# A change to a kernel

A Trainium2 kernel in raw Bass. Each change is traced through the code before it is run; then its result is given, and at the end why.

## The inputs

From the reference program:

~~~python
D_MODEL = 1024
BATCH = 1
SEQ = 512
DEPTH = 2
N_MIXERS = 2
EPS = 1e-6
NEG_INF = -1e30
HG_HEADS = 8
HG_DK = 128
HG_DV = D_MODEL // HG_HEADS
HG_CHUNK = 64
NSA_HEADS = 16
NSA_KV = 4
NSA_GROUP = NSA_HEADS // NSA_KV
NSA_HD = D_MODEL // NSA_HEADS
CMP_LEN = 32
CMP_STRIDE = 16
SEL_LEN = 64
SEL_TOPK = 16
WINDOW = 512
Q_BLOCK = 32
FORCED_SCORE = 1e4
D_FF = 2816
CONV_W = 3
DEPTH_2 = 1
FFN_RES_WEIGHT = 0.5
CONV_DIM = D_MODEL
CONV_K = 3
GLA_HEADS = 4
GLA_DK = D_MODEL // 2 // GLA_HEADS
GLA_DV = D_MODEL // GLA_HEADS
GLA_QK = GLA_HEADS * GLA_DK
GLA_V = GLA_HEADS * GLA_DV
GATE_RANK = 16
GATE_TAU = 16.0
CHUNK = 64
IN_SIZES = (CONV_DIM, CONV_DIM, CONV_DIM, GLA_QK, GLA_QK, GLA_V, GATE_RANK, GLA_V, D_MODEL, D_MODEL)
IN_COLS = sum(IN_SIZES)
SPLIT_POINTS = tuple(int(s) for s in np.cumsum(IN_SIZES)[:-1])
_drawn_inputs = setup_inputs
def setup_inputs(seed=0):
    out = dict(first_inputs(seed))
    for name, value in second_inputs(seed + 1).items():
        if name != "x":
            out[name + "_2"] = value
    return out
def setup_inputs(seed=0):
    import zlib
    import numpy as np
    out = dict(_drawn_inputs(seed))
    spreads = {}
    factors = {'norm_mix': 4.277,
     'norm_ffn': 4.864,
     'hg_gnorm': 8.0,
     'nsa_cmp_pe': 4.323,
     'ffn_conv_b': 7.454,
     'norm_ffn1_g_2': 5.104,
     'norm_mix_g_2': 2.9,
     'gate_b_2': 4.664,
     'gla_norm_g_2': 96.659,
     'norm_ffn2_g_2': 36.008,
     'final_norm_g_2': 20.286}
    for name, (base, spread) in spreads.items():
        noise = np.random.default_rng([zlib.crc32(name.encode()), seed]).standard_normal(out[name].shape)
        drawn = base * np.exp(spread * noise) if base else spread * noise
        out[name] = __import__('jax').numpy.asarray(drawn.astype(out[name].dtype))
    for name, factor in factors.items():
        out[name] = (out[name] * factor).astype(out[name].dtype)
    return out
~~~

## The kernel

This version passes the check below. Parts that the changes do not touch are left out, as marked.

~~~python
import numpy as np
import concourse.bass as bass
from concourse import mybir
from contextlib import ExitStack
ALU = mybir.AluOpType
ACT = mybir.ActivationFunctionType
F32 = mybir.dt.float32
F32R = mybir.dt.float32r
U32 = mybir.dt.uint32
AX = mybir.AxisListType
P = 128
T = 512
# ... lines 13 to 22 left out
CHUNK = 64
NCHUNK = T // CHUNK
NSA_HEADS, NSA_GROUPS, HD = 16, 4, 64
CMP_LEN, CMP_STRIDE = 32, 16
NCMP = (T - CMP_LEN) // CMP_STRIDE + 1
# ... lines 28 to 32 left out
COLS = {}
# ... lines 34 to 52 left out
    def up(self, *key):
        self.count += 1
        self.points[key] = self.count
        return self.sem
# ... lines 57 to 65 left out
    def wait_ge(self, sem, value):
        if value > self.seen.get(sem.name, 0):
            self.seen[sem.name] = value
            self.eng.wait_ge(sem, value)
# ... lines 70 to 86 left out
def stream_plan():
    ada = [[("a", "ada", (l, g, kp), UNIT) for g in range(12) for kp in range(4)] for l in range(2)]
    def fm(name, tiles):
        return [("w", name, (n,), UNIT) for n in tiles]
# ... lines 91 to 95 left out
            out += extra[e:want]
            e = want
        return out
    def tm(name, groups):
        return [("w", name, (g, kp), UNIT) for g in groups for kp in range(4)]
    def down(name):
        return [("w", name, (n, k0), min(8, FT - k0) * P) for n in range(KT) for k0 in range(0, FT, 8)]
    def up(name):
        return fm(name, [t for j in range(FT) for t in (j, FT + j)])
    heads = [u for h in range(8) for name in ("hg_f", "hg_q", "hg_g") for u in fm(name, [h])]
    values = tm("hg_v", range(2))
    plan = ada[0][:16] + values[:4]
# ... lines 108 to 115 stand in the diff
    plan += fm("b_conv", [8 * s + i for i in range(8) for s in (1, 2, 0)])
    for i in range(8):
        plan += fm("b_ga", [i]) + fm("b_out_conv", [i])
    plan += fm("b_glr", [0])
    for h in range(4):
        plan += tm("b_v", [h // 2]) if h % 2 == 0 else []
        plan += fm("b_k", [h]) + fm("b_q", [h]) + fm("b_r", [2 * h, 2 * h + 1])
    for i in range(8):
        plan += fm("b_gb", [i]) + fm("b_out_gla", [i])
    plan += fm("b_o", range(8)) + up("bup2") + down("bdown2")
    return plan
PLACE = {0: 0, 1: 512, 3: 896, 2: 1024}
BANK_TILES, BANK_WIDTH = ((0,), (1, 3), (2,)), (512, 512, 256)
OFF_Q = [0, 128, 384, 768]
NSA_STEPS = [(pair, half, 4 * (2 * (pair // 4) + half) + pair % 4) for pair in range(8) for half in range(2)]
K_CHUNKS = [(k0, min(8, FT - k0)) for k0 in range(0, FT, 8)]
def build(nc, dram):
    plan = stream_plan()
    units = [u for u, entry in enumerate(plan) if entry[0] == "w"]
    n_w = len(units)
    with ExitStack() as ctx:
# ... lines 137 to 143 left out
        filled = mark("psum_filled")
# ... lines 145 to 149 left out
        nsa_act, nsa_vec, nsa_pool = mark("nsa_act"), mark("nsa_vec"), mark("nsa_pool")
# ... lines 151 to 199 left out
        def col(name, i=0, n=1):
            a, _ = COLS[name]
            return cols[:, a + i:a + i + n]
        place, emptied = {}, {}
        def bank(*key):
            return psum[place.get(key, 0)]
        def src_of(u):
            kind, name, index, n = plan[u]
# ... lines 208 to 229 left out
        hg_v = hg_take("v_tm", [P, 4, D])
# ... lines 231 to 243 left out
        class Gated:
            def __init__(self, tag, base, dv, block):
# ... lines 246 to 248 left out
                def take(name, shape, dt=F32):
                    size = int(np.prod(shape[1:])) * 4
                    t = at(f"{tag}_{name}", o[0], shape, dt)
                    o[0] += (size + 31) // 32 * 32
                    return t
# ... lines 254 to 285 left out
        v_tm = nsa_take("v", [P, 4, 8, HD])
# ... lines 287 to 289 left out
        kv_c = at("nsa_kv_c", shared, [P, 2, 4, T])
        cw1 = at("nsa_cw1", shared + 16 * KB, [P, 2, 16, HD])
        nsa_q = [nsa_take(f"q{i}", [P, T], F32R) for i in range(3)]
        bias_h = ada_acc
        dist = nsa_take("dist", [P, T])
        pc_t = nsa_take("pc_t", [P, T])
# ... lines 296 to 299 left out
        cw2 = nsa_take("cmp_w2", [HD, 2, HD])
        z = nsa_take("z", [HD, 2, 4, NCMP])
        pe_bias = nsa_take("pe_bias", [HD, 2])
        kc_hi = nsa_take("kc_hi", [P, 4, NC2], F32R)
        kc_lo = nsa_take("kc_lo", [P, 4, NC2], F32R)
        vc = nsa_take("vc", [NCMP, 4, HD])
# ... lines 306 to 329 left out
        first_of = {}
        for n, u in enumerate(units):
            first_of.setdefault(plan[u][1], n)
# ... lines 333 to 346 left out
        def tensor_program(e):
            w = Queue(e)
            walk = Walk()
            G, S, O = Ring(range(4)), Ring(range(4, 7)), Ring([7])
            holder = {}
            rest, mod_ring = [None], [S]
# ... lines 353 to 360 left out
            def fold(keep=0):
                while len(walk.sums) > keep:
                    l, g, a = walk.sums.pop(0)
                    begun = (l, g, 1) in ON_TENSOR
                    out = bank("mod", l, g)[:, 4:8] if begun else open_bank(mod_ring[0], "mod", l, g)
                    w.wait_ge(*ada_added(l, g, 3))
                    w.wait_ge(*constants("ones"))
                    for i in range(4):
                        m = e.matmul(out[:, i:i + 1], ada_acc[a][:, i * P:(i + 1) * P], ones[:, 0:1], start=True, stop=True)
                    m.then_inc(filled.up("mod", l, g), 1)
# ... lines 371 to 373 left out
            def step():
                kind, name, index, n = plan[walk.u]
# ... lines 376 to 379 left out
                elif index[2] == 0:
                    fold(keep=1)
# ... lines 382 to 384 left out
            def part_of_mod(u, l, g, kp):
# ... lines 386 to 388 left out
                for i in range(4):
                    for j in range(2):
                        m = e.matmul(out[:, i:i + 1], staged[u][:, j * T + i * P:j * T + (i + 1) * P],
                                     c_act[:, 2 * kp + j:2 * kp + j + 1], start=j == 0, stop=j == 1)
                m.then_inc(filled.up("mod_part", l, g, kp), 1)
            def take(*names):
                q = walk.taken
                follow(q + (len(names) if rest[0] is not None else 4))
                for i, n in enumerate(names):
                    assert plan[units[q + i]][1:3] == n, (plan[units[q + i]], n)
                walk.taken += len(names)
                return list(range(q, q + len(names)))
            def follow_ahead(n):
                for _ in range(2):
# ... lines 403 to 405 left out
            def multiply(outs, qs, tokens, src, ready, k0, nk, first, last, keys, between=None, w0=0):
                for i in range(nk):
                    k = k0 + i
                    ws = slice((w0 + i) * P, (w0 + i + 1) * P)
                    if between is not None and i == between[0]:
                        between[1]()
                    for out, q, key in zip(outs, qs, keys):
# ... lines 413 to 415 left out
                        x_hi, x_lo = (t[:, tokens] for t in src(k))
# ... lines 417 to 439 left out
            def products(norm, names, src=None, ready=None, folds=True):
                qs = take(*((n, (i,)) for n, i in names))
                outs = [open_bank(G, n, i) for n, i in names]
                if src is not None:
                    multiply(outs, qs, FULL, src, ready, 0, KT, True, True, names)
                elif rest[0] is not None:
                    rest[0] = None
                    firsts = [(*n, "half") for n in names]
                    multiply(outs, qs, HALVES[0], rows(h_hi, h_lo), h_made(norm, 0), 0, KT, True, True, firsts,
                             (1, lambda: means(norm, 1)))
                    follow_ahead(len(names))
                    multiply(outs, qs, HALVES[1], rows(h_hi, h_lo), h_made(norm, 1), 0, KT, True, True, names)
                    filled.also("h_read", norm)
                else:
                    between = None
                    if late_norm[0] is not None:
                        late_norm[0] = None
                        between = (4, lambda: means(norm, 2))
                    multiply(outs, qs, FULL, rows(h_hi, h_lo), h_made(norm, 1), 0, KT, True, True, names, between)
                    filled.also("h_read", norm)
                if folds:
                    fold()
            def token_products(norm, name, group):
                outs = [open_bank(G, name, group, tok) for tok in range(4)]
                for kp in range(4):
                    q, = take((name, (group, kp)))
                    hi, lo = w_hi[q % SPLIT_SLOTS], w_lo[q % SPLIT_SLOTS]
                    w.wait_ge(*weights_lo(q))
                    for tok in range(4):
                        c = slice(tok * P, (tok + 1) * P)
                        if kp == 0 and tok == 2 and rest[0] is not None:
                            rest[0] = None
                            means(norm, 1)
                            follow_ahead(1)
                        for j in range(2):
                            k = 2 * kp + j
                            ws = slice(j * T, (j + 1) * T)
                            w.wait_ge(*norm_vec("h", norm, k, 0 if tok < 2 else 1))
                            e.matmul(outs[tok], h_hi[:, k, c], hi[:, ws], start=k == 0, stop=False)
                            e.matmul(outs[tok], h_hi[:, k, c], lo[:, ws], start=False, stop=False)
                            m = e.matmul(outs[tok], h_lo[:, k, c], hi[:, ws], start=False, stop=k == KT - 1)
                        if kp == 3 or tok == 3:
                            m.then_inc(filled.up(name, group, tok) if kp == 3 else filled.up("part", q), 1)
                    filled.also("unit", q)
                    filled.also("h_read", norm)
                    fold()
            def add_to_x(s, src, ready, begin=0):
# ... lines 487 to 491 left out
                for n in range(begin, full):
                    out = open_bank(G, s.name, n)
                    for k0, nk in s.chunks:
                        q, = unit(n, (k0, nk))
                        whole = k0 + nk == end
                        multiply([out], [q], FULL, src, ready, k0, nk, k0 == 0, whole, [(s.name, n) if whole else ("part", q)])
                        fold()
# ... lines 499 to 503 left out
                for k0, nk in s.chunks[:-2]:
                    q, = unit(n, (k0, nk))
                    for half in range(2):
                        multiply([outs[half]], [q], HALVES[half], src, ready, k0, nk, k0 == 0, False, [("part", q)])
                    fold()
                late = s.chunks[-2:]
                qs = unit(n, *late)
                for half in range(2):
                    for i, ((k0, nk), q) in enumerate(zip(late, qs)):
                        whole = i == len(late) - 1
                        between = (4, lambda: means(s.norm, 0)) if half == 1 and i == 0 else None
                        multiply([outs[half]], [q], HALVES[half], src, ready, k0, nk, k0 == 0, whole,
                                 [(s.name, n, half) if whole else ("part", q)], between)
                rest[0] = s.norm
                if s.norm == LAST_NORM:
                    means(s.norm, 1)
            def ffn(f):
                up, down, conv, norm = FFNS[f]
                for j in range(FT):
                    products(norm, [(up, j), (up, FT + j)])
# ... lines 524 to 567 left out
            while walk.u < 17:
                step()
                if walk.u in (4, 8):
                    fold()
# ... lines 572 to 578 left out
            fold()
# ... lines 580 to 583 left out
            def hg_product(name, h, folds=False):
# ... lines 585 to 588 left out
                if folds:
                    fold()
# ... lines 591 to 650 left out
            fold()
            mod_ring[0] = S
            hg_mean_of_squares(6)
            hg_scores(7)
            out_part(1, 0, 6)
            hg_states(7)
            out_part(2, 0, 6)
            hg_output(7)
            outs.append(open_bank(G, "hg_out", 3))
            out_part(3, 0, 6)
            hg_mean_of_squares(7)
            for n in range(4):
                out_part(n, 6, 1)
            for n in range(4):
# ... lines 665 to 670 stand in the diff
            out = open_bank(G, "nsa_gate", 0)[0:48, :]
            w.wait_ge(*weights_lo(q))
            for k in range(KT):
                ws = slice(48 * k, 48 * k + 48)
                e.matmul(out, hi[:, ws], h_hi[:, k, :], start=k == 0, stop=False)
                e.matmul(out, hi[:, ws], h_lo[:, k, :], start=False, stop=False)
# ... lines 677 to 690 stand in the diff
            for kv in range(2):
                for l in range(16):
                    m = e.matmul(out[0:HD, kv:kv + 1], cw1[:, kv, l, :], col("pe", 16 * kv + l), start=l == 0, stop=l == 15)
            m.then_inc(filled.up("pe"), 1)
            out = open_bank(S, "cmp")
            w.wait_ge(*nsa_act("kv_c", 3))
            w.wait_ge(*nsa_vec("kv_c", 3))
            for kv in range(2):
                to = out[0:HD, 4 * NCMP * kv:4 * NCMP * (kv + 1)].rearrange("p (g n) -> p g n", g=4)
                for l in range(16):
                    tokens = kv_c[:, kv, :, l:l + CMP_STRIDE * (NCMP - 1) + 1:CMP_STRIDE]
                    m = e.matmul(to, cw1[:, kv, l, :], tokens, start=l == 0, stop=l == 15)
            m.then_inc(filled.up("cmp"), 1)
            products(2, [("nsa_kv", 4)])
            out = open_bank(S, "kc")
            w.wait_ge(*nsa_act("z", 1))
            e.matmul(out[0:HD, 0:4 * NCMP], cw2[:, 0, :], z[:, 0, :, :].rearrange("p g n -> p (g n)"),
                     start=True, stop=True).then_inc(filled.up("kc"), 1)
            out = open_bank(S, "vc")
            for g in range(4):
                m = e.matmul(out[0:NCMP, HD * g:HD * g + HD], z[:, 1, g, :], cw2[:, 1, :], start=True, stop=True)
            m.then_inc(filled.up("vc"), 1)
            for i in (6, 5, 7):
                products(2, [("nsa_kv", i)])
            G3, HQ = Ring(range(3)), Ring([3])
            q_unit, q_out = [None], [None]
            def query_part(pair, k0, nk):
                if k0 == 0:
                    q_unit[0], = take(("nsa_q", (pair,)))
                    q_out[0] = open_bank(HQ, "nsa_q", pair)
                last = k0 + nk == KT
                multiply([q_out[0]], [q_unit[0]], FULL, rows(h_hi, h_lo), h_made(2, 1), k0, nk, k0 == 0, last,
                         [("nsa_q", pair) if last else ("part", q_unit[0], k0)], w0=k0)
                if last:
                    filled.also("h_read", 2)
            def compressed_scores(n):
# ... lines 727 to 730 left out
                for i in range(4):
                    to = out[:, NC2 * i:NC2 * (i + 1)]
                    lhs = nsa_q[n % 3][:, i * P:(i + 1) * P]
# ... lines 734 to 736 left out
            def branch_scores(n, br, i):
                pair, par, _ = NSA_STEPS[n]
                keys, wd = k2[pair // 4], (i + 1) * P
                out = open_bank(S, "s", n, br, i)
                lhs = nsa_q[n % 3][:, i * P:(i + 1) * P]
# ... lines 742 to 764 left out
            def branch_values(n, br):
# ... lines 766 to 771 left out
                for b, tiles in enumerate(BANK_TILES):
                    w.wait_ge(*nsa_act("pt", n, br, b))
                    for j in tiles:
                        wd, a = T - j * P, PLACE[j]
                        m = e.matmul(out[:, j * P:T], v_tm[:, j, 4 * br + g, :], probs_t[br][:, a:a + wd], start=br == 0 and j == 0,
                                     stop=br == 1 and j == 2)
                    m.then_inc(filled.up("val", n, br, b), 1)
            def compressed_values(n):
                w.wait_ge(*nsa_act("pc_t", n))
                w.wait_ge(*nsa_act("vc"))
                e.matmul(head_rows(n), vc[:, NSA_STEPS[n][2] // 4, :], pc_t[0:NCMP, :], start=False,
# ... lines 783 to 837 left out
            for i in range(8):
                products(5, [("b_conv", 8 + i)])
                products(5, [("b_conv", 16 + i)])
                products(5, [("b_conv", i)])
            for i in range(8):
                products(5, [("b_ga", i)])
                products(5, [("b_out_conv", i)], rows(c_hi, c_lo), lambda k: conv_vec("c", k))
            products(5, [("b_glr", 0)])
# ... lines 846 to 861 left out
            for h in range(6):
# ... lines 863 to 872 left out
                if h < 4:
                    products(5, [("b_k", h)])
# ... lines 875 to 879 left out
                if h < 4:
                    products(5, [("b_q", h)])
                if busy:
                    gla_states(late)
                for i in range(2):
                    if h < 4:
                        products(5, [("b_r", 2 * h + i)])
                    if busy:
                        gla_output(late, i)
            for i in range(8):
                products(5, [("b_gb", i)])
                products(5, [("b_out_gla", i)], rows(g_hi, g_lo), lambda k: gla.vec("split", k))
# ... lines 892 to 894 left out
        def scalar_program(e):
            w = Queue(e)
            walk = Walk()
            rest, late_norm = [None], [None]
            def step():
                kind, name, index, n = plan[walk.u]
                if kind == "w":
# ... lines 902 to 905 left out
                    e.activation(w_hi[q % SPLIT_SLOTS][:, 0:n], source[:, 0:n], ACT.Copy).then_inc(weights_hi.up(q), 1)
# ... lines 907 to 911 left out
            def take(n=1):
                split_to(walk.taken + (n if rest[0] is not None else 4))
                walk.taken += n
            def square(norm, k, half, tokens, weight=None):
                which = 0 if weight is None else 1
# ... lines 917 to 922 left out
                if weight is None:
# ... lines 924 to 947 left out
            def norm_tiles(norm, tiles, half, during=(), limit=SPLIT_SLOTS):
                tokens = FULL if half == 2 else HALVES[half]
                name, layer, which, two = NORMS[norm]
                for k in tiles:
                    v, hi = hl32[:, k, tokens], h_hi[:, k, tokens]
                    w.wait_ge(*norm_vec("value", norm, k, half))
                    if layer is None:
                        e.activation(hi, v, ACT.Copy).then_inc(norm_act.up("hi", norm, k, half), 1)
# ... lines 956 to 960 left out
            def finish_norm(n):
                norm, rest[0] = rest[0], None
                inverse_rms(norm, 1)
                norm_tiles(norm, range(6, KT), 0)
                norm_tiles(norm, range(KT), 1, during=(3, 5), limit=walk.taken - n + 4)
            def load_log_exp():
                e.preload_act_table_set("natural_log_exp_and_others")
            def gained(norm, k):
                w.wait_ge(*norm_vec("value", norm, k))
                e.activation(h_hi[:, k, :], hl32[:, k, :], ACT.Copy).then_inc(norm_act.up("hi", norm, k), 1)
            def add_to_x(s):
                for n in range(KT if s.norm in LATE else KT - 1):
                    for _ in s.chunks:
                        take()
                    square(s.norm, n, 0, FULL)
                    if s.weight is not None:
# ... lines 977 to 982 left out
                for _ in s.chunks[:-2]:
                    take()
                take(len(s.chunks[-2:]))
                for half in range(2):
# ... lines 987 to 989 left out
                    if s.weight is not None:
                        square(s.norm, KT - 1, half, HALVES[half], s.weight)
                rest[0] = s.norm
# ... lines 993 to 996 left out
            def ffn(f):
                up, down, conv, norm = FFNS[f]
                for j in range(FT):
                    if rest[0] is not None:
                        take(2)
                        finish_norm(2)
                    else:
                        take(2)
                    if late_norm[0] is not None:
# ... lines 1006 to 1008 left out
                    w.wait_ge(*ffn_vec("scaled" if conv is None else "conv", f, j))
                    e.activation(s, s, ACT.Silu).then_inc(ffn_act.up("silu", f, j), 1)
                    w.wait_ge(*ffn_vec("product", f, j))
                    e.activation(mid_hi[:, j, :], s, ACT.Copy).then_inc(ffn_act.up("mid", f, j), 1)
                load_log_exp()
                add_to_x(down)
            def keys_copy(s, h):
                w.wait_ge(*filled(s.tag, "kst", h))
                e.activation(s.kst[:, :, :].rearrange("p a b -> p (a b)"), bank(s.tag, "kst", h),
                             ACT.Copy).then_inc(s.act.up("kst", h), 1)
# ... lines 1019 to 1043 left out
            e.activation(lb[:, :], lb[:, :], ACT.Sigmoid).then_inc(start_act.up("lb"), 1)
# ... lines 1045 to 1052 left out
            for g in range(2):
                for kp in range(4):
                    take()
                for tok in range(4):
                    w.wait_ge(*filled("hg_v", g, tok))
                    e.activation(hg_v[:, tok, g * T:(g + 1) * T], bank("hg_v", g, tok), ACT.Copy).then_inc(hg_act.up("v", g, tok), 1)
                    emptied["hg_v", g, tok] = hg_act("v", g, tok)
            for h in range(10):
# ... lines 1061 to 1065 left out
                if 0 <= late < 8:
# ... lines 1067 to 1069 left out
                    e.activation(hg_g[late % 2][:, :], bank("hg_g", late), ACT.Sigmoid).then_inc(hg_act.up("g", late), 1)
                if h < 8:
# ... lines 1072 to 1075 left out
                    e.activation(f, bank("hg_f", h), ACT.Sigmoid).then_inc(hg_act.up("f", h), 1)
                    if h >= 1:
                        w.wait_ge(*hg_vec("weighed", h - 1))
                    e.activation(hg_kq[:, 0, :], bank("hg_f", h), ACT.Sigmoid, scale=-1.0).then_inc(hg_act.up("k", h), 1)
# ... lines 1080 to 1092 left out
                if 0 <= late < 8:
# ... lines 1094 to 1096 left out
                    e.activation(hg_kst[:, :, :].rearrange("p a b -> p (a b)"), bank("hg_kst", late),
                                 ACT.Copy).then_inc(hg_act.up("kst", late), 1)
# ... lines 1099 to 1121 left out
                    w.wait_ge(*hg_vec("squares", h))
                    e.activation(squares, squares, ACT.Exp).then_inc(hg_act.up("squares", h), 1)
                if older >= 0:
                    w.wait_ge(*hg_vec("gated", older))
                    e.activation(on_hi[:, older, :], hg_g[older % 2][:, :], ACT.Copy).then_inc(hg_act.up("split", older), 1)
                if h < 8:
                    take()
                if 0 <= late < 8:
                    w.wait_ge(*filled("hg_o", late))
                    if late >= 1:
                        w.wait_ge(*filled("hg_mean", late - 1))
                    e.activation(hg_sq[:, :], bank("hg_o", late), ACT.Square).then_inc(hg_act.up("square", late), 1)
# ... lines 1134 to 1152 stand in the diff
                for par in range(2):
                    src = bank("nsa_kv", tile)[64 * par:64 * par + 64, :]
# ... lines 1155 to 1161 stand in the diff
                    w.wait_ge(*filled("nsa_kv", i))
                    src = bank("nsa_kv", i)[0:64, :]
# ... lines 1164 to 1170 stand in the diff
                if i == 3:
                    w.wait_ge(*filled("cmp"))
                    w.wait_ge(*nsa_vec("pe_bias"))
                    for kv in range(2):
                        a = kv * 4 * NCMP
                        e.activation(z[:, kv, :, :].rearrange("p g n -> p (g n)"), bank("cmp")[0:HD, a:a + 4 * NCMP],
                                     ACT.Silu, bias=pe_bias[:, kv:kv + 1]).then_inc(nsa_act.up("z", kv), 1)
                    emptied["cmp",] = nsa_act("z", 1)
                if i == 4:
                    src = bank("kc")[0:HD, 0:4 * NCMP].rearrange("p (g n) -> p g n", n=NCMP)
                    w.wait_ge(*filled("kc"))
                    w.wait_ge(*nsa_pool("kc_zero"))
                    for half in range(2):
                        e.activation(kc_hi[64 * half:64 * half + 64, :, 0:NCMP], src, ACT.Copy).then_inc(nsa_act.up("kc", half), 1)
                    w.wait_ge(*filled("vc"))
                    e.activation(vc[:, :, :].rearrange("p g d -> p (g d)"), bank("vc")[0:NCMP, 0:4 * HD], ACT.Copy).then_inc(nsa_act.up("vc"), 1)
                    emptied["vc",] = nsa_act("vc")
            def queries(pair):
                w.wait_ge(*filled("nsa_q", pair))
                for half in range(2):
# ... lines 1191 to 1193 left out
                    e.activation(nsa_q[n % 3][0:64, :], bank("nsa_q", pair)[64 * half:64 * half + 64, :], ACT.Copy).then_inc(nsa_act.up("q", n), 1)
            def branch_exp(n, br, i):
# ... lines 1196 to 1200 left out
                e.activation(dst, dst, ACT.Exp, scale=-1.0, bias=maxes[n % 2][:, 1 + br, i:i + 1],
                             accum_out=sums[n % 2][:, 1 + br, i:i + 1]).then_inc(nsa_act.up("exp", n, br, i), 1)
            def branch_copy(n, br):
                for b, wd in enumerate(BANK_WIDTH):
# ... lines 1205 to 1207 left out
                    e.activation(probs_t[br][:, 512 * b:512 * b + wd], bank("pt", n, br, b)[:, 0:wd],
                                 ACT.Copy).then_inc(nsa_act.up("pt", n, br, b), 1)
                    emptied["pt", n, br, b] = nsa_act("pt", n, br, b)
            def compressed_copy(n):
# ... lines 1212 to 1214 left out
                e.activation(pc_t[0:NCMP, :], bank("ct", n)[0:NCMP, :], ACT.Copy).then_inc(nsa_act.up("pc_t", n), 1)
                emptied["ct", n] = nsa_act("pc_t", n)
            def result(n):
                pair, half, _ = NSA_STEPS[n]
                at_ = slice(64 * half, 64 * half + 64)
                w.wait_ge(*filled("val", n, 1, 2))
                e.activation(no_tiles(pair)[0][at_, :], bank("no", n)[at_, :], ACT.Copy).then_inc(nsa_act.up("o", n), 1)
            take()
            queries(0)
            for n in range(18):
# ... lines 1225 to 1233 left out
                if n < 16:
# ... lines 1235 to 1237 left out
                    e.activation(cb, cb, ACT.Exp, scale=HD ** -0.5).then_inc(nsa_act.up("cexp", n), 1)
# ... lines 1239 to 1256 left out
            for i in range(8):
                for s in range(3):
                    take()
                    if rest[0] is not None:
                        finish_norm(1)
# ... lines 1262 to 1264 left out
                e.activation(conv_a[i % 3][:, :], bank("b_conv", 8 + i), ACT.Copy).then_inc(conv_act.up("cc", i), 1)
                emptied["b_conv", 8 + i] = conv_act("cc", i)
                w.wait_ge(*conv_vec("gated", i))
                e.activation(c_hi[:, i, :], conv_y[i % 3][:, :], ACT.Copy).then_inc(conv_act.up("c", i), 1)
            for i in range(8):
# ... lines 1270 to 1274 left out
                e.activation(a, bank("b_ga", i), ACT.Sigmoid).then_inc(conv_act.up("ga", i), 1)
# ... lines 1276 to 1278 left out
            e.activation(glr[:, :], bank("b_glr", 0)[0:16, :], ACT.Copy).then_inc(gla.act.up("glr"), 1)
# ... lines 1280 to 1290 left out
            def gla_square(h, d):
                o = gla_o[:, 2 * h + d, :]
                w.wait_ge(*filled("gla", "o", h, d))
                e.activation(o, bank("gla", "o", h, d), ACT.Copy).then_inc(gla.act.up("o", h, d), 1)
# ... lines 1295 to 1299 left out
            for h in range(6):
# ... lines 1301 to 1307 left out
                if h in (0, 2):
                    for kp in range(4):
                        take()
                    for tok in range(4):
                        w.wait_ge(*filled("b_v", h // 2, tok))
                        if h == 2:
                            w.wait_ge(*filled("gla", "o", 1, 1))
                        e.activation(gla_v[:, tok, :], bank("b_v", h // 2, tok), ACT.Copy).then_inc(gla.act.up("v", h // 2, tok), 1)
                        emptied["b_v", h // 2, tok] = gla.act("v", h // 2, tok)
                if h < 4:
# ... lines 1318 to 1322 left out
                    e.activation(gla_k[:, :], bank("b_k", h), ACT.Copy).then_inc(gla.act.up("k", h), 1)
# ... lines 1324 to 1330 left out
                if h < 4:
# ... lines 1332 to 1338 left out
                    e.activation(gla_q[:, :], bank("b_q", h), ACT.Copy, scale=float(P) ** -0.5).then_inc(gla.act.up("q", h), 1)
                    emptied["b_q", h] = gla.act("q", h)
                for i in range(2):
                    if h < 4:
# ... lines 1343 to 1346 left out
                        e.activation(gla_r[r % 4][:, :], bank("b_r", r), ACT.Sigmoid).then_inc(gla.act.up("r", r), 1)
# ... lines 1348 to 1351 left out
            for i in range(8):
                w.wait_ge(*gla.vec("gated", i))
                e.activation(g_hi[:, i, :], gla_o[:, i, :], ACT.Copy).then_inc(gla.act.up("split", i), 1)
            for i in range(8):
# ... lines 1356 to 1363 left out
                e.activation(s, bank("b_gb", i), ACT.Sigmoid).then_inc(gla.act.up("gb", i), 1)
                emptied["b_gb", i] = gla.act("gb", i)
                w.wait_ge(*gla.vec("msum", i))
                e.activation(m_hi[:, i, :], s, ACT.Copy).then_inc(gla.act.up("merged", i), 1)
# ... lines 1368 to 1371 left out
        def vector_program(e):
            w = Queue(e)
            walk = Walk()
            rest, late_norm = [None], [None]
            def fold(keep=0):
                while len(walk.sums) > keep:
                    l, g = walk.sums.pop(0)
                    w.wait_ge(*filled("mod", l, g))
                    w.wait_ge(cols_landed, 16)
                    to, sums_at = mod[:, l, 4 * g:4 * g + 4], bank("mod", l, g)[:, 0:4]
                    if (l, g, 1) in ON_TENSOR:
                        e.tensor_reduce(to, bank("mod", l, g)[:, 0:8].rearrange("p (s i) -> p i s", i=4), AX.X,
                                        ALU.add).then_inc(mod_made.up("sum", l, g), 1)
                        w.wait_ge(*mod_made("sum", l, g))
                        sums_at = to
                    e.tensor_tensor(to, sums_at, col("ada_b", 48 * l + 4 * g, 4), ALU.add).then_inc(mod_made.up(l, g), 1)
                    emptied["mod", l, g] = mod_made(l, g)
            def step():
                kind, name, index, n = plan[walk.u]
# ... lines 1391 to 1400 left out
                else:
                    l, g, kp = index
                    if kp == 0:
                        fold(keep=1)
# ... lines 1405 to 1408 left out
                    for j in quarters:
                        k = 2 * kp + j
                        ws = source[:, j * T:(j + 1) * T]
                        if k == 0:
# ... lines 1413 to 1415 left out
                            e.tensor_scalar(acc, ws, c_act[:, 0:1], None, ALU.mult).then_inc(ada_added.up(l, g, kp, "first"), 1)
                            w.wait_ge(*ada_added(l, g, kp, "first"))
                        else:
                            key = (l, g, kp) if j == 1 else (l, g, kp, "first")
                            if kp > 0 and j == 0:
                                w.wait_ge(*ada_added(l, g, kp - 2 if (l, g, kp - 1) in ON_TENSOR else kp - 1))
# ... lines 1422 to 1425 left out
                    if kp == 3:
# ... lines 1427 to 1431 left out
            def take(n=1):
                split_to(walk.taken + (n if rest[0] is not None else 4))
                walk.taken += n
            def residual(s, n, half, tokens):
                key = (s.name, n) if half is None else (s.name, n, half)
# ... lines 1437 to 1444 left out
                if half is None:
                    norm_vec.also("x", s.norm, n, 1)
            def norm_gain(norm):
                name, layer, which, two = NORMS[norm]
                if layer is None:
# ... lines 1450 to 1465 left out
            def norm_tiles(norm, tiles, half, g, during=(), limit=SPLIT_SLOTS):
# ... lines 1467 to 1483 left out
                for k in tiles:
# ... lines 1485 to 1488 left out
                    if layer is None:
# ... lines 1490 to 1499 left out
            def finish_norm(n):
                norm, rest[0] = rest[0], None
                two = NORMS[norm][3]
                if two:
                    variance(norm, 1)
                g = col(NORMS[norm][0], 0, 8) if NORMS[norm][1] is None else gain[:, :]
                norm_tiles(norm, range(6, KT), 0, g)
                norm_tiles(norm, range(KT), 1, g, during=(3, 5), limit=walk.taken - n + 4)
# ... lines 1508 to 1529 left out
            def add_to_x(s):
                for n in range(KT if s.norm in LATE else KT - 1):
                    for _ in s.chunks:
                        take()
                        fold()
# ... lines 1535 to 1540 left out
                for _ in s.chunks[:-2]:
                    take()
                    fold()
# ... lines 1544 to 1561 left out
                rest[0] = s.norm
            def causal_conv(mk, key, done, out, source, wts, bias=None):
                if bias is None:
# ... lines 1565 to 1573 left out
            def ffn(f):
                up, down, conv, norm = FFNS[f]
                for j in range(FT):
                    if rest[0] is not None:
                        take(2)
                        finish_norm(2)
                    else:
                        take(2)
                    fold()
                    s = act_sb[j % 3][:, :]
                    if conv is not None:
# ... lines 1585 to 1591 left out
                    else:
                        if late_norm[0] is not None:
# ... lines 1594 to 1613 left out
            def mask_scores(s, h):
# ... lines 1615 to 1619 left out
                for i in range(2):
                    half = slice(64 * i, 64 * i + 64)
                    m, src = (a[half, 0:4 * CHUNK].rearrange("p (c t) -> p c t", t=CHUNK) for a in (s.mask, bank(s.tag, "scores", h)))
                    e.copy_predicated(sc[half, :, half], m, src).then_inc(s.vec.up("masked" if i else "masked0", h), 1)
# ... lines 1624 to 1656 left out
            def state_chain(s, h):
# ... lines 1658 to 1663 left out
                for c0 in range(0, NCHUNK - 1, per):
                    w.wait_ge(*filled(s.tag, "states", h, c0))
                    end = min(c0 + per, NCHUNK - 1)
                    for c in range(c0, end):
                        src = bank(s.tag, "states", h, c0, c % 2)[:, (c - c0) // 2 * dv:(c - c0) // 2 * dv + dv]
                        key = ("states", h) if c == NCHUNK - 2 else ("state", h, c)
                        if c == 0:
                            e.tensor_copy(st[:, 1, :], src).then_inc(s.vec.up(*key), 1)
                        else:
                            w.wait_ge(*s.vec("state", h, c - 1))
                            e.scalar_tensor_tensor(out=st[:, c + 1, :], in0=st[:, c, :], scalar=dec[:, c:c + 1], in1=src,
# ... lines 1675 to 1687 left out
            fold()
# ... lines 1689 to 1691 left out
            for g in range(2):
                for kp in range(4):
                    take()
                    fold()
            for h in range(10):
# ... lines 1697 to 1721 left out
                fold()
# ... lines 1723 to 1751 left out
                if 0 <= late < 8:
                    dec, src = hg_dec[late % 2], bank("hg_states", late)
# ... lines 1754 to 1757 left out
                    e.tensor_copy(hg_st[:, 0, :], src[:, 0:P]).then_inc(hg_vec.up("state", late, 0), 1)
                    w.wait_ge(*hg_vec("state", late, 0))
                    e.scalar_tensor_tensor(out=hg_st[:, 1, :], in0=hg_st[:, 0, :], scalar=dec[:, 1:2], in1=src[:, P:2 * P], op0=ALU.mult,
                                           op1=ALU.add).then_inc(hg_vec.up("state", late, 1), 1)
                    w.wait_ge(*hg_vec("state", late, 1))
                    e.scalar_tensor_tensor(out=hg_st[:, 2, :], in0=hg_st[:, 1, :], scalar=dec[:, 2:3], in1=src[:, 2 * P:3 * P], op0=ALU.mult,
# ... lines 1764 to 1772 left out
                    w.wait_ge(*hg_act("qi", h))
                    inter = hg_e[:, 5:8, :][:, 0:2 + h % 2:1 + h % 2, :]
                    e.tensor_tensor(inter, inter, kq, ALU.mult).then_inc(hg_vec.up("weigh_inter", h), 1)
                    w.wait_ge(*hg_act("squares", h))
                    for i, half in enumerate(HG_SQUARES):
                        to = halves_of(hg_e, (2 + i) * T, (2 + i) * T, 2 * half)
                        e.tensor_tensor(to, to, halves_of(hg_kq, 0, T, 2 * half), ALU.mult).then_inc(hg_vec.up("weighed", h), 1)
                if older >= 0:
                    w.wait_ge(*hg_act("split", older))
                    e.tensor_tensor(on_lo[:, older, :], hg_g[older % 2][:, :], on_hi[:, older, :].bitcast(F32),
                                    ALU.subtract).then_inc(hg_vec.up("split", older), 1)
                if h < 8:
# ... lines 1785 to 1796 stand in the diff
                    src = bank("nsa_kv", tile)[64 * par:64 * par + 64, :]
                    w.wait_ge(*nsa_act("keys", tile, par))
                    for half in range(2):
                        at_ = slice(64 * half, 64 * half + 64)
                        e.tensor_tensor(keys[at_, par, br, 1, :], src, keys[at_, par, br, 0, :].bitcast(F32),
# ... lines 1802 to 1808 stand in the diff
                    w.wait_ge(*filled("nsa_kv", i))
# ... lines 1810 to 1819 stand in the diff
                    e.tensor_scalar(g0, g0, valid0[:, 0:1], None, ALU.mult).then_inc(nsa_vec.up("gate"), 1)
                if i == 3:
                    w.wait_ge(*filled("pe"))
                    e.tensor_copy(pe_bias[:, :], bank("pe")[0:HD, 0:2]).then_inc(nsa_vec.up("pe_bias"), 1)
                    emptied["pe",] = nsa_vec("pe_bias")
                if i == 4:
                    src = bank("kc")[0:HD, 0:4 * NCMP].rearrange("p (g n) -> p g n", n=NCMP)
                    w.wait_ge(*nsa_act("kc", 1))
                    for half in range(2):
                        at_ = slice(64 * half, 64 * half + 64)
                        e.tensor_tensor(kc_lo[at_, :, 0:NCMP], src, kc_hi[at_, :, 0:NCMP].bitcast(F32),
                                        ALU.subtract).then_inc(nsa_vec.up("kc", half), 1)
                    emptied["kc",] = nsa_vec("kc", 1)
            scale = HD ** -0.5
            def queries(pair):
                for half in range(2):
                    n = 2 * pair + half
                    q = nsa_q[n % 3]
                    w.wait_ge(*nsa_act("q", n))
                    e.tensor_tensor(q[64:P, :], bank("nsa_q", pair)[64 * half:64 * half + 64, :], q[0:64, :].bitcast(F32),
                                    ALU.subtract).then_inc(nsa_vec.up("q", n), 1)
                emptied["nsa_q", pair] = nsa_vec("q", 2 * pair + 1)
            def branch_max(n, br, i):
                wd = (i + 1) * P
                dst, src = probs[(2 * n + br) % 3][:, OFF_Q[i]:OFF_Q[i] + wd], bank("s", n, br, i)[:, 0:wd]
# ... lines 1845 to 1851 left out
                e.tensor_tensor_reduce(dst, src, bias_h[n % 2][:, 384 - P * i:T], -scale, 3.0e38, ALU.add, ALU.min,
                                       maxes[n % 2][:, 1 + br, i:i + 1]).then_inc(nsa_vec.up("max", n, br, i), 1)
                emptied["s", n, br, i] = nsa_vec("max", n, br, i)
            def factors(n):
                cb, sm = pc[n % 2][:, :, :], sums[n % 2]
                w.wait_ge(*nsa_act("cexp", n))
# ... lines 1858 to 1862 left out
                w.wait_ge(*nsa_act("exp", n, 1, 3))
# ... lines 1864 to 1891 left out
            def result(n):
                pair, half, _ = NSA_STEPS[n]
                at_ = slice(64 * half, 64 * half + 64)
                hi, lo = no_tiles(pair)
                w.wait_ge(*nsa_act("o", n))
# ... lines 1897 to 1927 left out
            for i in range(8):
                for s in range(3):
                    take()
                    if rest[0] is not None:
                        finish_norm(1)
# ... lines 1933 to 1979 left out
            for h in range(6):
# ... lines 1981 to 1986 left out
                if h in (0, 2):
                    for kp in range(4):
# ... lines 1989 to 2031 left out
        def gpsimd_program(e):
# ... lines 2033 to 2127 left out
            scale = HD ** -0.5
# ... lines 2129 to 2151 left out
        def sync_program(e):
            w = Queue(e)
            done = [0]
            def load_to(u1):
                for u in range(done[0], min(u1, len(plan))):
                    if u not in STAGED and ring_at(u) >= RAW_SLOTS:
                        b = u - RAW_SLOTS
                        kind, name, index, n = plan[b]
                        w.wait_ge(*(weights_lo("raw", b) if kind == "w" else ada_added(*index)))
                    e.dma_start(raw_of(u)[:, 0:plan[u][3]], src_of(u)).then_inc(landed(u)[0], 16)
                done[0] = max(done[0], min(u1, len(plan)))
            e.dma_start(cols[:, 0:NCOLS], dram["cols"]).then_inc(cols_landed, 16)
# ... lines 2164 to 2170 stand in the diff
            load_to(units[first_of["b_glr"]] + 4)
            w.wait_ge(*filled("b_out_conv", 7))
            e.dma_start(gup[:, :], dram["gate_w_up"]).then_inc(gup_landed, 16)
            load_to(len(plan))
            for half in range(2):
                tokens = HALVES[half]
                for k in (3, 7):
                    w.wait_ge(*norm_vec("out", k, half))
                    e.dma_start(dram["out"][:, k - 3:k + 1, tokens], x[:, k - 3:k + 1, tokens]).then_inc(out_stored, 16)
            w.wait_ge(out_stored, 16 * 4)
        for program in (tensor_program, scalar_program, vector_program, gpsimd_program, sync_program):
            program(Dry())
# ... lines 2183 to 2186 left out
        def _(eng):
            tensor_program(eng)
        @block.scalar
        def _(eng):
            scalar_program(eng)
        @block.vector
        def _(eng):
            vector_program(eng)
        @block.gpsimd
        def _(eng):
            gpsimd_program(eng)
        @block.sync
        def _(eng):
            sync_program(eng)
def _tiles(w, cols=None):
    w = w if cols is None else w[:, cols]
# ... lines 2203 to 2209 left out
def kernel(**inputs):
# ... lines 2211 to 2215 left out
    q_cols = np.concatenate([np.arange(HD * h, HD * h + HD) for h in order])
# ... lines 2217 to 2220 left out
    pe = a["nsa_cmp_pe"][0].reshape(2, 2, 16, HD).transpose(1, 3, 0, 2).reshape(P, 32)
# ... lines 2222 to 2233 left out
    arrays = {
# ... lines 2235 to 2239 left out
        "nsa_q": _tiles(nsa, q_cols), "nsa_kv": _tiles(nsa, kv_cols), "nsa_v": _wide(nsa[:, v_cols]),
        "nsa_gate": np.ascontiguousarray(nsa[:, 2560:2608].reshape(8, P, 48).transpose(1, 0, 2)).reshape(1, P, 8 * 48),
        "nsa_out": _tiles(a["nsa_w_out"][0][q_cols, :]),
        "cmp_w1": np.ascontiguousarray(a["nsa_cmp_w1"][0].reshape(2, 2, 16, HD, HD).transpose(1, 3, 0, 2, 4)).reshape(P, 2, 16, HD),
# ... lines 2244 to 2262 left out
~~~

## The check

Each version is built for the chip and then run in the instruction-level simulator with its race detector on. The run must end, and the outputs must be finite and agree with the reference within bounds. A version can fail by a data race, a semaphore race, a deadlock, NaN or inf, wrong values, a read of memory that it has not written, or a refusal by the build. The simulator fills memory that was never written with NaN and refuses most reads of bytes that still belong to an earlier tile. The race detector takes semaphore waits and drains, with what follows from them, as order. Queue order serves between TensorE's matmuls and transposes, except in the row-tile case below; on another engine it does not order a compute instruction's write after an earlier compute instruction's read, whatever the distance. It also counts as data races, when nothing orders them, two engines on one PSUM bank and 32-partition quadrant, reads included; two matmuls from different row tiles of one tiling mode into one bank and quadrant; and two Pool instructions in which different Q7 cores both read or both write the same 16 partitions, the cores being counted from each operand's start partition. A wait on an engine's compute instruction covers its earlier compute instructions. Most reads of SBUF or PSUM bytes last written under another tensor's name are refused, padding included.

## Change 1, to the kernel above

~~~diff
--- before.py
+++ after.py
@@ -108,8 +108,8 @@
     plan += mix(values[4:], ada[0][16:22]) + mix(heads, ada[0][22:40]) + fm("hg_out", range(8))
     ffn0 = up("up0") + down("down0")
     plan += mix(ffn0[:-8], ada[0][40:] + ada[1]) + ffn0[-8:]
-    plan += tm("nsa_v", range(1)) + [("w", "nsa_gate", (0,), 8 * 48)]
-    plan += fm("nsa_kv", (0, 1, 2, 3, 4, 6, 5, 7)) + fm("nsa_q", range(8))
+    plan += fm("nsa_kv", (0, 1)) + tm("nsa_v", range(1)) + [("w", "nsa_gate", (0,), 8 * 48)]
+    plan += fm("nsa_kv", (2, 3, 4, 6, 5, 7)) + fm("nsa_q", range(8))
     plan += fm("nsa_out", range(8))
     plan += up("up1") + down("down1")
     plan += up("bup1") + down("bdown1")
@@ -665,6 +665,7 @@
                 out_part(n, 7, 1)
             add_to_x(HG_OUT, rows(on_hi, on_lo), lambda k: hg_vec("split", k), begin=4)
             ffn(0)
+            products(2, [("nsa_kv", 0), ("nsa_kv", 1)])
             token_products(2, "nsa_v", 0)
             q, = take(("nsa_gate", (0,)))
             hi, lo = w_hi[q % SPLIT_SLOTS], w_lo[q % SPLIT_SLOTS]
@@ -677,14 +678,13 @@
                 m = e.matmul(out, lo[:, ws], h_hi[:, k, :], start=False, stop=k == KT - 1)
             m.then_inc(filled.up("nsa_gate", 0), 1)
             filled.also("unit", q)
-            products(2, [("nsa_kv", 0)])
+            products(2, [("nsa_kv", 2)])
             out = open_bank(S, "gate_t")
             w.wait_ge(*nsa_act("gate_rows"))
             for tok in range(4):
                 m = e.transpose(out[:, 48 * tok:48 * tok + 48], pc_t[0:48, tok * P:(tok + 1) * P], ident[0:48, 0:48])
             m.then_inc(filled.up("gate_t"), 1)
-            for i in (1, 2, 3):
-                products(2, [("nsa_kv", i)])
+            products(2, [("nsa_kv", 3)])
             out = open_bank(S, "pe")
             w.wait_ge(cmp_landed, 32)
             w.wait_ge(cols_landed, 16)
@@ -1134,19 +1134,20 @@
             load_log_exp()
             add_to_x(HG_OUT)
             ffn(0)
-            for kp in range(4):
+            take(2)
+            finish_norm(2)
+            def values_and_gate():
+                for kp in range(4):
+                    take()
+                for tok in range(4):
+                    src = bank("nsa_v", 0, tok).rearrange("p (g d) -> p g d", d=HD)
+                    w.wait_ge(*filled("nsa_v", 0, tok))
+                    e.activation(v_tm[:, tok, :, :], src, ACT.Copy).then_inc(nsa_act.up("v", tok), 1)
+                    emptied["nsa_v", 0, tok] = nsa_act("v", tok)
                 take()
-                if rest[0] is not None:
-                    finish_norm(1)
-            for tok in range(4):
-                src = bank("nsa_v", 0, tok).rearrange("p (g d) -> p g d", d=HD)
-                w.wait_ge(*filled("nsa_v", 0, tok))
-                e.activation(v_tm[:, tok, :, :], src, ACT.Copy).then_inc(nsa_act.up("v", tok), 1)
-                emptied["nsa_v", 0, tok] = nsa_act("v", tok)
-            take()
-            w.wait_ge(*filled("nsa_gate", 0))
-            e.activation(pc_t[0:48, :], bank("nsa_gate", 0)[0:48, :], ACT.Sigmoid).then_inc(nsa_act.up("gate_rows"), 1)
-            emptied["nsa_gate", 0] = nsa_act("gate_rows")
+                w.wait_ge(*filled("nsa_gate", 0))
+                e.activation(pc_t[0:48, :], bank("nsa_gate", 0)[0:48, :], ACT.Sigmoid).then_inc(nsa_act.up("gate_rows"), 1)
+                emptied["nsa_gate", 0] = nsa_act("gate_rows")
             def stack_keys(tile):
                 keys, br = k2[tile % 2], (tile - 4) // 2
                 w.wait_ge(*filled("nsa_kv", tile))
@@ -1155,7 +1156,10 @@
                     for half in range(2):
                         e.activation(keys[64 * half:64 * half + 64, par, br, 0, :], src, ACT.Copy).then_inc(nsa_act.up("keys", tile, par), 1)
             for i in (0, 1, 2, 3, 4, 6, 5, 7):
-                take()
+                if i == 2:
+                    values_and_gate()
+                if i >= 2:
+                    take()
                 if i >= 4:
                     stack_keys(i)
                 else:
@@ -1164,7 +1168,7 @@
                     for half in range(2):
                         to = kv_c[64 * half:64 * half + 64, i // 2, 2 * (i % 2), 0:T - 16 * half]
                         e.activation(to, src[:, 16 * half:T], ACT.Copy).then_inc(nsa_act.up("kv_c", i), 1)
-                if i == 0:
+                if i == 2:
                     w.wait_ge(*filled("gate_t"))
                     e.activation(gate[:, :, :].rearrange("p a b -> p (a b)"), bank("gate_t")[:, 0:192], ACT.Copy).then_inc(nsa_act.up("gate"), 1)
                     emptied["gate_t",] = nsa_act("gate")
@@ -1785,12 +1789,9 @@
                     take()
             add_to_x(HG_OUT)
             ffn(0)
-            for kp in range(4):
-                take()
-                if rest[0] is not None:
-                    finish_norm(1)
-                fold()
-            take()
+            take(2)
+            finish_norm(2)
+            fold()
             def stack_keys(tile):
                 keys, br = k2[tile % 2], (tile - 4) // 2
                 for par in range(2):
@@ -1802,7 +1803,11 @@
                                         ALU.subtract).then_inc(nsa_vec.up("keys", tile), 1)
                 emptied["nsa_kv", tile] = nsa_vec("keys", tile)
             for i in (0, 1, 2, 3, 4, 6, 5, 7):
-                take()
+                if i == 2:
+                    for _ in range(5):
+                        take()
+                if i >= 2:
+                    take()
                 if i >= 4:
                     stack_keys(i)
                 else:
@@ -1810,10 +1815,11 @@
                     src = bank("nsa_kv", i)[64:P, :]
                     for half in range(2):
                         to = kv_c[64 * half:64 * half + 64, i // 2, 2 * (i % 2) + 1, 0:T - 16 * half]
+                        if half:
+                            w.wait_ge(*nsa_act("kv_c", i))
                         e.tensor_copy(to, src[:, 16 * half:T]).then_inc(nsa_vec.up("kv_c", i), 1)
-                    w.wait_ge(*nsa_act("kv_c", i))
                     emptied["nsa_kv", i] = nsa_vec("kv_c", i)
-                if i == 0:
+                if i == 2:
                     g0 = gate[:, 0, :].rearrange("p (h b) -> p h b", b=3)[:, :, 0:1]
                     w.wait_ge(*nsa_act("gate"))
                     w.wait_ge(*nsa_pool("valid"))
@@ -2164,7 +2170,7 @@
             load_to(6)
             for i in range(2):
                 e.dma_start(x[:, 4 * i:4 * i + 4, :], dram["x"][:, 4 * i:4 * i + 4, :]).then_inc(x_landed[i], 16)
-            load_to(units[first_of["nsa_v"]] + 4)
+            load_to(units[first_of["nsa_kv"]] + 4)
             w.wait_ge(*filled("down0", KT - 1, 1))
             e.dma_start(cw1[:, :, :, :], dram["cmp_w1"]).then_inc(cmp_landed, 16)
             e.dma_start(cw2[:, :, :], dram["cmp_w2"]).then_inc(cmp_landed, 16)
~~~

### Trace

1. Hunks in order.
 - `stream_plan`: units of `nsa_kv` 0 and 1 move ahead of the four `nsa_v` units and `nsa_gate`.
 - Tensor, after `ffn(0)`: adds `products(2, [("nsa_kv", 0), ("nsa_kv", 1)])`; touches ring G (banks 0-3) and `filled`.
 - Tensor, after the gate: `nsa_kv` 2 replaces 0 before `gate_t`, and only 3 follows it; ring S is opened in the same order.
 - Scalar: `take(2)`, `finish_norm(2)`; the value and gate copies become `values_and_gate()`, called at i == 2; takes only for i >= 2.
 - Scalar: the `gate` copy moves from i == 0 to i == 2.
 - Vector: `take(2)`, `finish_norm(2)`, one `fold()`; five takes at i == 2; takes for i >= 2.
 - Vector: the wait on `nsa_act("kv_c", i)` moves before the second `tensor_copy`; the `g0` scaling moves to i == 2.
 - Sync: the load limit after the `x` loads is taken from `first_of["nsa_kv"]`.

2. Do the unit walks agree? Let s be the first unit after `down0`. Plan: kv0 = s, kv1 = s+1, nsa_v kp 0..3 = s+2..s+5, gate = s+6, kv2 = s+7, kv3 = s+8, kv4 = s+9, then 6, 5, 7 to s+12. Tensor: 2 by `products`, 4 by `token_products`, 1 gate, then 2, 3, 4, and 6, 5, 7: 13 units in that order, which the assert in `take` also demands. Scalar: 2 + 4 + 1 + 6 = 13. Vector: 2 + 5 + 6 = 13. Before, all three had 4 + 1 + 8 = 13. The first query unit is s+13 for all. Closed.

3. The pending norm. `add_to_x` of `down0` leaves `rest[0] = s.norm` in all programs. The first tensor consumer is now `products` in its `elif rest[0] is not None` arm: half 0 of both outputs under "half" keys, `means(norm, 1)` before i == 1, `follow_ahead(2)`, then half 1. This is the arm that `ffn` drives with two names, and `ffn` pairs it with `take(2)`, `finish_norm(2)` on scalar and vector, just as here. Does the second half's `start` damage the first? The Trainium skill's PSUM page says a first matmul clears bits over the whole bank but not data; half 0 was ended (`True, True`), nothing adds to it later. Closed.
 `token_products` now finds `rest[0]` None and skips `means`; it still waits `norm_vec("h", norm, k, 0 or 1)`. Fine.

4. Can the look-ahead split block? `take(2)` with rest set: `split_to(s + 2)`. `finish_norm` has `limit=walk.taken - n + 4` = s + 2 - 2 + 4 = s+4, the same as the old s + 1 - 1 + 4. Sync loads to `units[first_of["nsa_kv"]] + 4`; that name's first unit is s, where `nsa_v` stood, so the limit is unchanged. It then waits `filled("down0", KT - 1, 1)`. That fill needs only units below s, and the last `down0` take (two units, from s-2) looks ahead to s+2. No cycle through sync.

5. Does `token_products` hang on its banks? Let b be the next G slot. Opens: kv0 b, kv1 b+1, v tok0 b+2, tok1 b+3, tok2 b, tok3 b+1, gate b+2, kv2 b+3, kv3 b, kv4 b+1. Tok2 and tok3 need kv0 and kv1 emptied, that is `nsa_vec("kv_c", 0)` and `("kv_c", 1)`. Vector reaches both copies after `finish_norm` and `fold` with no further take; scalar reaches its copies for i = 0, 1 likewise. Each waits only for `filled("nsa_kv", i)`, already issued. Vector's half-1 copy waits `nsa_act("kv_c", i)`, and scalar waits for nothing of vector there. No cycle. From the eighth open (kv2) the ring positions equal the old ones, since 7 opens precede it in both.

6. Is the emptied value enough now? This bank reuse is new: tok2 overwrites kv0's bank, which scalar read at partitions 0:64 and vector at 64:128. `emptied["nsa_kv", i] = nsa_vec("kv_c", i)` names the last vector copy. Formerly the wait on scalar stood after that copy's increment, so the value alone did not cover scalar's reads. Formerly kv0's bank was reused by kv4, after tensor had waited `nsa_act("kv_c", 3)` for `cmp`. Now tok2 comes much sooner. The new line `if half: w.wait_ge(*nsa_act("kv_c", i))` stands before the half-1 copy. `points[key]` holds the second `up`, so it is scalar's half-1 completion; the vector copy that raises the final `kv_c` value starts after it. Tensor's wait therefore covers scalar's two reads and vector's two. This closes both the overwrite and the bank conflict.
 Vector half 0 may read beside scalar: partitions 64:128 against 0:64, different quadrants of one bank, which the PSUM page states may be accessed together.

7. Middle trip: tokens and splits. At s+2 and s+3 splits exist from `finish_norm`. For s+4, scalar's first take in `values_and_gate` starts at taken = s+2 and splits to s+6 exclusive; vector does the same on its first of five takes. If slots are as few as four, splitting s+5 needs s+1 filled, true before the kv1 copy. The fourth take (taken s+5) splits s+8, needing s+4 filled; tensor gets there with units already split. The value copies wait `filled("nsa_v", 0, tok)`, whose last unit s+5 was split at the first take. The fifth take splits s+9, needing s+5. Then the gate unit s+6 is split on both engines. The sixth vector take splits s+10, needing s+6 filled, which depends on nothing later. No cycle.

8. The gate chain. Tensor: gate matmuls, kv2 product, then `w.wait_ge(*nsa_act("gate_rows"))`. Scalar raises `gate_rows` inside `values_and_gate`, before its kv2 take, whose split s+10 needs only the gate unit. Kv2 at b+3 needs tok1 emptied, which scalar did before the gate copy. Scalar at i == 2 copies kv2, then waits `filled("gate_t")`; tensor transposes right after kv2. Vector at i == 2 copies kv2, then waits `nsa_act("gate")`. Kv3 at b needs tok2 emptied, done. Pe and cmp follow as before, and `cmp` still waits both `kv_c` 3 marks. Closed.

9. `kv_c` is written earlier. It lies at `shared`; the older tenants stand in omitted lines. Which readers might still be there? All writers wait `filled("nsa_kv", 0)`. Tensor order puts every `down0` matmul before that, and the products waited for all of h in both halves, so scalar's and vector's norm tiles are behind it. Does anything write those bytes between this write and `cmp`'s read? Among the candidates are `v_tm`, `pc_t` and `gate`. `v_tm` is read long after `kv_c` is written in the old order too, so it must be disjoint; `pc_t` rows were being transposed while scalar's kv0 copy could run, so an overlap would have raced there. Pool's lines are left out; no printed line brings it there.

10. `fold`: the last ada units precede `ffn0[-8:]`, and the look-ahead of the `down0` takes walks past them with folds after. Dropped folds have nothing pending. Tensor's and vector's folds stay matched.

11. Weighing. Counts, banks, norm completion and waits agree. The riskiest access is the write of `nsa_v` tok2 and tok3 into the banks of kv0 and kv1 while scalar might still read; the moved wait before vector's half-1 copy closes it. What remains is unseen pool code and unseen tenants of `shared`. The forecast is a pass.

Verdict before the run: it passes the check (chance of passing: 88 in 100).

### Result

The version passed the check. It also gave the right result on a Trainium2 chip.

## Why change 1 passed

A near version failed with a data race:

~~~text
PsumBankConflict: PSUM bank conflict (core 0): PE WRITE(bank3) and the earlier Activation READ(bank3) both use PSUM bank 3, partitions 0-31, and nothing orders them: the earlier instruction is Activation instruction #390 and engine PE is only synchronized with Activation instructions through #388.
Prior Instruction I-14544 : ACT Activation out=[dt.float32@nsa_kv_c_134_set+263168:[[4096, 64], [1, 496]]] in=[dt.float32@bank3_set+16:[[512, 64], [1, 496]], 0, 1, 0] func=ActivationFunctionType.Copy  update:S[nsa_act]++1
[cut]
~~~

From that version to this one:

~~~diff
--- before.py
+++ after.py
@@ -1816,6 +1816,7 @@
                     for half in range(2):
                         to = kv_c[64 * half:64 * half + 64, i // 2, 2 * (i % 2) + 1, 0:T - 16 * half]
+                        if half:
+                            w.wait_ge(*nsa_act("kv_c", i))
                         e.tensor_copy(to, src[:, 16 * half:T]).then_inc(nsa_vec.up("kv_c", i), 1)
-                    w.wait_ge(*nsa_act("kv_c", i))
                     emptied["nsa_kv", i] = nsa_vec("kv_c", i)
                 if i == 2:
~~~

The weak place is the bank handover. `emptied["nsa_kv", i] = nsa_vec("kv_c", i)` tells TensorE only about VectorE, while ScalarE reads rows 0:64 of the same bank. After the change four `nsa_v` banks open soon after kv0 and kv1, so tok2 and tok3 reuse their banks. The line `w.wait_ge(*nsa_act("kv_c", i))` before VectorE's half-1 copy makes the final `kv_c` value imply both ScalarE reads.

The near version had that wait after the increment. Its message fits kv1: the read starts 16 columns in and is 496 long (half 1), and output offset 263168 = 64·4096 + 1024, so partition 64, slot 2, i = 1. The writer is likely tok3's matmul. PE is synchronized through #388, which fits kv0's second copy: VectorE waited for kv0's copies before its kv1 copies, but nothing carried kv1's, #390.

In the kernel before the change, the late wait sufficed: kv0 to kv3's banks went to kv4, 6, 5 and 7, after `cmp` had waited `nsa_act("kv_c", 3)`.

The deciding rule is the checker's, shown by the message: two engines on one bank and quadrant need an order. The PSUM page of the Trainium skill gives the same hazard on the chip.

The trace in hindsight. The forecast was right. Step 6 decided it: it saw that the emptied value alone did not cover ScalarE and that the moved wait does, which the near run confirms. Recounted: 13 units on each of the three engines; kv0's bank goes to tok2 and kv1's to tok3; seven opens precede kv2, as before.

Step 9 rested on left-out lines (Pool, the tenants of `shared`) and on how the old order behaved; steps 4 and 7 rested on the bodies of `split_to`, `norm_tiles` and `follow`, which are left out in whole or in part. The pass settles those doubts for the simulator, and the chip run gave the right result.

To carry over. When a reordering makes a PSUM bank that two engines read be reused sooner, check that the increment the next writer waits for comes after a wait on the other reader, since a wait placed behind that increment is not carried by it.
